# A change to a kernel

A Trainium2 kernel in Tile. Each change is traced through the code before it is run; then its result is given, and at the end why.

## The inputs

From the reference program:

~~~python
D_MODEL = 1024
BATCH = 1
SEQ = 512
DEPTH = 2
N_MIXERS = 2
N_SSD_LAYERS = (DEPTH + N_MIXERS - 1) // N_MIXERS
N_LRU_LAYERS = DEPTH // N_MIXERS
SSD_EXPAND = 2
SSD_D_INNER = SSD_EXPAND * D_MODEL
SSD_HEADDIM = 64
SSD_HEADS = SSD_D_INNER // SSD_HEADDIM
SSD_GROUPS = 4
SSD_HPG = SSD_HEADS // SSD_GROUPS
SSD_D_STATE = 128
SSD_CONV = 4
SSD_CHUNK = 128
SSD_CONV_DIM = SSD_D_INNER + 2 * SSD_GROUPS * SSD_D_STATE
SSD_IN_DIM = SSD_D_INNER + SSD_CONV_DIM + SSD_HEADS
LRU_WIDTH = 1280
LRU_HEADS = 10
LRU_BLOCK = LRU_WIDTH // LRU_HEADS
LRU_CONV = 4
LRU_C = 8.0
D_FF = 4 * D_MODEL
FFN_CONV = 3
EPS = 1e-6
N_EVEN = (DEPTH + 1) // 2
N_ODD = DEPTH // 2
HGRN_DIM = D_MODEL // 2
HGRN_HEAD_DIM = 128
HGRN_HEADS = HGRN_DIM // HGRN_HEAD_DIM
HGRN_CHUNK = 64
S5_DIM = D_MODEL - HGRN_DIM
S5_GROUP = 16
S5_GROUPS = S5_DIM // S5_GROUP
S5_STATE = 64
S5_DT_MIN = 1e-3
S5_DT_MAX = 1e-1
EVEN_IN = 4 * HGRN_DIM + S5_DIM
MLA_HEADS = 8
MLA_Q_RANK = 384
MLA_KV_RANK = 256
def setup_inputs(seed=0):
    out = dict(first_inputs(seed))
    for name, value in second_inputs(seed + 1).items():
        if name != "x":
            out[name + "_2"] = value
    return out
def setup_inputs(seed=0):
    import zlib
    import numpy as np
    out = dict(_drawn_inputs(seed))
    spreads = {}
    factors = {'ssd_conv_b': 3.292,
     'lru_b_gx': 8.0,
     'lru_b_ga': 8.0,
     'lru_b_out': 3.267,
     'ffn_conv_b': 3.815,
     'norm_mix_g_2': 6.161,
     'norm_ffn_g_2': 5.36,
     'final_norm_g_2': 8.309,
     'hgrn_lb_logits_2': 3.295,
     'hgrn_norm_g_2': 8.0,
     's5_a_re_2': 64.0,
     's5_a_im_2': 64.0,
     's5_log_dt_2': 64.0,
     's5_b_re_2': 64.0,
     's5_b_im_2': 64.0,
     's5_c_re_2': 64.0,
     's5_c_im_2': 64.0,
     's5_b_glu_2': 46.584,
     'mla_q_norm_g_2': 8.0,
     'mla_kv_norm_g_2': 8.0,
     'ffn_conv_b_2': 7.817}
    for name, (base, spread) in spreads.items():
        noise = np.random.default_rng([zlib.crc32(name.encode()), seed]).standard_normal(out[name].shape)
        drawn = base * np.exp(spread * noise) if base else spread * noise
        out[name] = __import__('jax').numpy.asarray(drawn.astype(out[name].dtype))
    for name, factor in factors.items():
        out[name] = (out[name] * factor).astype(out[name].dtype)
    return out
~~~

## The kernel

This version passes the check below. Parts that the changes do not touch are left out, as marked.

~~~python
import numpy as np
import concourse.bass as bass
import concourse.tile as tile
from concourse import mybir
from concourse.masks import make_identity
F32 = mybir.dt.float32
F32R = mybir.dt.float32r
I32 = mybir.dt.int32
AF = mybir.ActivationFunctionType
ALU = mybir.AluOpType
AX = mybir.AxisListType
PSUM = bass.MemoryType.PSUM
DRAM = bass.MemoryType.DRAM
P = 128
T = 512
KD = 8
EPS = 1e-6
FF1 = 32
FF2 = 22
def _cols(v):
    return np.ascontiguousarray(v.reshape(-1, P).T)
def _blocks(w):
    k, m = w.shape
    return w.reshape(k // P, P, m // P, P).transpose(0, 2, 1, 3)
def _pad_cols(w, m):
    return np.concatenate([w, np.zeros((w.shape[0], m - w.shape[1]), w.dtype)], 1)
def _chunks(w, order, per):
    b = _blocks(w)
    ks = np.array([k for k, _ in order])
    js = np.array([j for _, j in order])
    g = b[ks, js]
    n = len(order) // per
    return np.ascontiguousarray(
        g.reshape(n, per, P, P).transpose(0, 2, 1, 3).reshape(n, P, per * P))
def _up(w, js):
    kt = w.shape[0] // P
    return _chunks(w, [(k, j) for j in js for k in range(kt)], kt)
def _down(w, groups):
    return _chunks(w, [(k, j) for ks in groups for j in range(w.shape[1] // P) for k in ks], 8)
def _by_channel(n):
    return np.arange(n).reshape(-1, 8, 16).transpose(0, 2, 1).reshape(-1)
def _groups(*sizes):
    out, k = [], 0
    for n in sizes:
        out.append(tuple(range(k, k + n)))
        k += n
    return out
G_SSD = _groups(4, 4, 4, 2, 2)
G_LRU = _groups(4, 4, 2)
G_EVEN = [(4, 5, 6, 7), (0, 1), (2, 3)]
G_MLA = _groups(4, 2, 2)
G_FF = {FF1: _groups(*(4,) * 7, 2, 2), FF2: _groups(*(4,) * 5, 2)}
N_CHUNKS = (41 + 16) + (20 + 3 + 10) + 2 * 96 + 2 * 66 + (20 + 2 + 8) + (6 + 4 + 6 + 8)
class Vec:
    def __init__(self):
        self.at, self.parts, self.n = {}, [], 0
    def add(self, name, a):
        self.at[name] = (self.n, a.shape[1])
        self.parts.append(a)
        self.n += a.shape[1]
def layout(i):
    out, v = {}, Vec()
    def bc(a):
        return np.broadcast_to(a.reshape(1, -1), (P, a.size))
    for l in range(2):
# ... lines 66 to 96 left out
    def two(a, b):
        return np.concatenate([a, b], 0)
# ... lines 99 to 108 left out
    out["freq"] = np.ascontiguousarray(np.tile(f.astype(np.float32), 4).reshape(P, 1))
    return out, v.at
def weights(i, used):
# ... lines 112 to 126 left out
    parts.update(lin=lin, lg=lg, lout=_down(i["lru_w_out"][0], G_LRU))
    bc = _by_channel(512)
    w = i["even_w_in_2"][0]
    w = np.concatenate([w[:, :2048], w[:, 2048 + bc]], 1)
    kj = [(k, j) for j in range(16, 20) for k in range(KD)]
    kj += [(k, j) for k in range(KD) for j in range(8, 12)]
    for h in range(4):
        kj += [(k, j) for j in (4 + h, h, 12 + h) for k in range(KD)]
    wo = i["even_w_out_2"][0]
    wo = np.concatenate([wo[:512], wo[512 + bc]], 0)
    parts.update(ein=_chunks(w, kj, 8), glu=_down(i["s5_w_glu_2"][0][bc][:, bc], _groups(4)),
                 eout=_down(wo, G_EVEN))
    w = i["odd_w_in_2"][0]
# ... lines 140 to 161 left out
class Pool:
    def __init__(self, pool, allocs):
        self.pool, self.allocs = pool, allocs
    def tile(self, shape, dt, name, tag=None, bufs=None):
        kw = {k: v for k, v in (("tag", tag), ("bufs", bufs)) if v is not None}
        t = self.pool.tile(shape, dt, name=name, **kw)
        if tag is not None:
            self.allocs.setdefault((id(self), tag), []).append(t.tensor.name)
        return t
class Chunk:
    def __init__(self, halves):
        self.halves = halves
    def blk(self, n):
        hi, lo = self.halves[n // 4]
        s = slice((n % 4) * P, (n % 4) * P + P)
        return hi[:, s], lo[:, s]
class Weights:
    def __init__(self, c, ap):
        self.c, self.ap, self.n = c, ap, ap.shape[0]
        self.used, self.count, self.halves, self.raw = [], {}, [], None
        self.look, self.plan, self.done = 2, ("av",), 0
    def load(self):
        c, i = self.c, self.done // 2
        m = min(2, self.n - i)
        self.raw = c.wraw.tile([P, 2, 1024], F32, name="raw", tag="raw")
        if i:
            c.nc.sync.dma_start(self.raw[:, :m], self.ap[i:i + m].rearrange("j p f -> p j f"))
    def load_half(self, h):
        s = slice((h % 2) * T, (h % 2) * T + T)
        self.c.nc.sync.dma_start(self.raw[:, h // 2, s], self.ap[h // 2][:, s])
    def _half(self):
# ... lines 193 to 197 left out
        hi = c.wsp.tile([P, T], F32R, name="wh", tag="wh")
        lo = c.wsp.tile([P, T], F32R, name="wl", tag="wl")
# ... lines 200 to 207 left out
    def ahead(self, n):
        while self.done < min(n, 2 * self.n):
            self._half()
    def next(self, name):
        i = len(self.used)
        self.used.append((name, self.count.get(name, 0)))
        self.count[name] = self.count.get(name, 0) + 1
        self.ahead(2 * i + 2 + self.look)
        return Chunk(self.halves[2 * i:2 * i + 2])
class Flow:
    def __init__(self):
        self.t, self.q, self.n = 0.0, [], 0
    def spawn(self, gen, prio, delay=0.0, cond=None):
        self.q.append([prio, self.n, gen, self.t + delay, cond])
        self.n += 1
    def run(self):
        while self.q:
            ok = [e for e in self.q if e[4] is None or e[4]()]
            now = [e for e in ok if e[3] <= self.t]
            if not now:
                self.t = min(e[3] for e in ok)
                continue
            e = min(now, key=lambda v: (v[0], v[1]))
            try:
                r = next(e[2])
            except StopIteration:
                self.q.remove(e)
                continue
            self.t += r[0]
            e[3] = self.t + r[1]
            e[4] = r[2] if len(r) > 2 else None
def build(tc, nc, aps, at, stages):
# ... lines 240 to 243 left out
    with ExitStack() as st:
        def pool(name, bufs=1, space=None, **kw):
            if space is not None:
                kw["space"] = space
            return Pool(st.enter_context(tc.tile_pool(name=name, bufs=bufs, **kw)), c.allocs)
# ... lines 249 to 256 left out
        V, A, G, PE = nc.vector, nc.scalar, nc.gpsimd, nc.tensor
        W = Weights(c, aps["w"])
        nv = aps["vec"].shape[1]
        vec = const.tile([P, nv], F32, name="vec")
        x = [main.tile([P, T], F32, name=f"x{k}") for k in range(KD)]
# ... lines 262 to 271 left out
        def vc(name, j=0, n=1):
            o, m = at[name]
            assert j + n <= m
            return vec[:, o + j:o + j + n]
        ones = const.tile([P, P], F32, name="ones")
        G.memset(ones, 1.0)
        ident = const.tile([P, P], F32, name="ident")
        make_identity(nc, ident)
        epsb = const.tile([P, 1], F32, name="epsb")
        G.memset(epsb, EPS)
        eps4 = const.tile([P, 1], F32, name="eps4")
        G.memset(eps4, 4 * EPS)
        FINE = True
        HALF = (slice(0, 256), slice(256, 512))
        FULL = slice(0, T)
        def tmp(name, w=T, dt=F32):
            return wk.tile([P, w], dt, name=name, tag="t")
        def mmps(tag="mm"):
            if tag == "mm":
                return mmpool.tile([P, T], F32, name=tag, tag=tag)
            return c.ps.tile([P, T], F32, name=tag, tag=tag, bufs=c.psb[tag])
        def tt(o, a, b, op=ALU.mult, eng=None):
            (eng or V).tensor_tensor(o, a, b, op=op)
        def mm3(ps, w, xx, first, last):
            (wh, wl), (xh, xl) = w, xx
            PE.matmul(ps, lhsT=wh, rhs=xh, start=first, stop=False)
            PE.matmul(ps, lhsT=wh, rhs=xl, start=False, stop=False)
            PE.matmul(ps, lhsT=wl, rhs=xh, start=False, stop=last)
        def cut(xx, sl):
            return xx[0][:, sl], xx[1][:, sl]
        def proj(ps, ch, xs, k0=0):
            n = len(xs)
            for k in range(n):
                mm3(ps, ch.blk(k0 + k), xs[k], k == 0, k == n - 1)
        def split_to(hi, lo, src, eng=None):
            A.copy(hi, src)
            tt(lo, src, hi.bitcast(F32), ALU.subtract, eng=eng)
            return hi, lo
        def split(pl, src, name, bufs=1, eng=None):
            return split_to(pl.tile([P, T], F32R, name=name + "h", tag=name + "h", bufs=bufs),
                            pl.tile([P, T], F32R, name=name + "l", tag=name + "l", bufs=bufs), src, eng)
        def split_in(src, k):
            return split_to(main.tile([P, T], F32R, name=f"xh{k}", tag=f"xh{k}"),
                            main.tile([P, T], F32R, name=f"xl{k}", tag=f"xl{k}"), src)
        def add_square(s, t, k, sl=FULL, eng=None):
            if k == 0:
                A.activation(s[:, sl], t[:, sl], AF.Square)
            else:
                q = tmp("sq")
                A.activation(q[:, sl], t[:, sl], AF.Square)
                tt(s[:, sl], s[:, sl], q[:, sl], ALU.add, eng=eng)
        def log_exp():
            tc.keep_in_program_order(A.preload_act_table_set("natural_log_exp_and_others"))
        def inv_rms(r, s, n, sl=FULL, eps=None, load=True, fine=False):
            if load:
                log_exp()
            ps = mmps("ax")
            PE.matmul(ps[:, sl], lhsT=ones, rhs=s[:, sl], start=True, stop=True)
            A.activation(r[:, sl], ps[:, sl], AF.Ln, scale=1.0 / n, bias=epsb if eps is None else eps)
            A.activation(r[:, sl], r[:, sl], AF.Exp, scale=-0.5)
# ... lines 332 to 337 left out
        def new_s():
            return rpool.tile([P, T], F32, name="S", tag="S")
        def new_r():
            return rpool.tile([P, T], F32, name="R", tag="R")
        def rstd(tiles, n, eps=None, eng=None, r=None):
            s, r = new_s(), new_r() if r is None else r
            for k, t in enumerate(tiles):
                add_square(s, t, k, eng=eng)
            inv_rms(r, s, n, eps=eps, fine=FINE)
            return r
        class Entry:
            def __init__(self, gain):
                self.gain, self.xs, self.s, self.r = gain, [None] * KD, new_s(), None
                self.squared = False
            def put(self, k, sl=FULL, square=True):
                gk = vc(self.gain, k)
                if self.xs[k] is None:
                    self.xs[k] = (main.tile([P, T], F32R, name=f"xh{k}", tag=f"xh{k}"),
                                  main.tile([P, T], F32R, name=f"xl{k}", tag=f"xl{k}"))
                hi, lo = self.xs[k]
                self.last = A.activation(hi[:, sl], x[k][:, sl], AF.Identity, scale=gk)
                V.scalar_tensor_tensor(lo[:, sl], x[k][:, sl], gk, hi[:, sl].bitcast(F32),
                                       op0=ALU.mult, op1=ALU.subtract)
                if square:
                    add_square(self.s, x[k], k, sl, eng=G)
                    self.squared = True
            def norm(self, load=True):
                if self.r is None:
                    if not self.squared:
                        with tc.issue_after(self.last.ins):
                            for k in range(KD):
                                add_square(self.s, x[k], k)
                    self.r = new_r()
                    inv_rms(self.r, self.s, KD * P, load=load, fine=FINE)
                return self.r
# ... lines 373 to 385 left out
        def copy_first(a, ps, j):
            A.copy(a, ps)
        def drain(gen):
            for _ in gen:
                pass
        def post_end(name, hs, acc, gpost, nxt, units, xo=None):
# ... lines 392 to 396 left out
            chs = [W.next(name) for _ in range(n)]
            s, r = new_s(), new_r()
            def dn(j, h):
                sl = HALF[h]
                ps = mmps(c.dn)
                for k in range(n):
                    mm3(ps[:, sl], chs[j // per].blk((j % per) * n + k), cut(hs[k], sl), k == 0, k == n - 1)
                tt(acc[j][:, sl], ps[:, sl], acc[j][:, sl], ALU.add)
                add_square(s, acc[j], j, sl)
            def newx(k, h):
                sl = HALF[h]
                t = tmp("nx")
                tt(t[:, sl], acc[k][:, sl], r[:, sl], eng=G)
                V.scalar_tensor_tensor(x[k][:, sl], t[:, sl], vc(gpost, k), (xo or x)[k][:, sl],
                                       op0=ALU.mult, op1=ALU.add)
                nxt.put(k, sl)
            for j in range(KD):
                dn(j, 0)
            for j in range(3):
                dn(j, 1)
            inv_rms(r, s, KD * P, HALF[0], load=False)
            for j in range(3, KD):
                dn(j, 1)
            for k in range(KD):
                newx(k, 0)
            uc = [W.next(u) for u in units]
            up = [mmps() for _ in units]
            for k in range(KD):
                for u, ps in zip(uc, up):
                    mm3(ps[:, HALF[0]], u.blk(k), cut(nxt.xs[k], HALF[0]), k == 0, k == KD - 1)
                if k == 1:
                    inv_rms(r, s, KD * P, HALF[1], load=False)
            for k in range(KD):
                newx(k, 1)
            for u, ps in zip(uc, up):
                for k in range(KD):
                    mm3(ps[:, HALF[1]], u.blk(k), cut(nxt.xs[k], HALF[1]), k == 0, k == KD - 1)
            W.look = 2
            return up
        def res_end(name, hs, nxt):
            n = len(hs)
            per = 8 // n
            for j in range(KD):
                if j % per == 0:
                    ch = W.next(name)
                ps = mmps(c.dn)
                proj(ps, ch, hs, k0=(j % per) * n)
                tt(x[j], ps, x[j], ALU.add)
                nxt.put(j)
            return []
        def final_end(name, hs):
# ... lines 448 to 454 left out
            def dn(j, h):
                sl = HALF[h]
                ps = mmps(c.dn)
                for k in range(n):
                    mm3(ps[:, sl], chs[j // per].blk((j % per) * n + k), cut(hs[k], sl), k == 0, k == n - 1)
                tt(x[j][:, sl], ps[:, sl], x[j][:, sl], ALU.add)
                add_square(s, x[j], j, sl)
            def outs(h):
                sl = HALF[h]
                for k in range(0, KD, 2):
                    o = tmp("o").rearrange("p (j t) -> p j t", j=2)
                    for j in range(2):
                        V.scalar_tensor_tensor(o[:, j], x[k + j][:, sl], vc("final", k + j), r[:, sl],
                                               op0=ALU.mult, op1=ALU.mult)
                    nc.sync.dma_start(aps["out"][:, k:k + 2, sl], o)
            for j in range(KD):
                dn(j, 0)
            for j in range(3):
                dn(j, 1)
            inv_rms(r, s, KD * P, HALF[0], load=False)
            for j in range(3, KD):
                dn(j, 1)
            outs(0)
            inv_rms(r, s, KD * P, HALF[1], load=False)
            outs(1)
        def conv(name, src, nt, w, b):
            o = tmp(name)
            A.activation(o, src[:, nt - 1:], AF.Identity, scale=w[nt - 1], bias=b)
            for j in range(nt - 1):
                V.scalar_tensor_tensor(o, src[:, j:j + T], w[j], o, op0=ALU.mult, op1=ALU.add)
            return o
        def padded(name, nt):
            t = tmp(name, nt - 1 + T)
            G.memset(t[:, :nt - 1], 0.0)
            return t
# ... lines 490 to 505 left out
        def warm_up():
            ps = mmps("ax")
            for _ in range(11):
                PE.matmul(ps[:, :P], lhsT=ones, rhs=ones, start=True, stop=True)
        def token_major(pl, r):
            pt = mmps("ax")
            for q in range(4):
                PE.transpose(pt[:, q * 32:q * 32 + 32], r[:32, q * P:q * P + P], ident[:32, :32])
            rt = pl.tile([P, 4], F32, name="rt")
            V.tensor_copy(rt, pt[:, :P].rearrange("p (q e) -> p q e", e=32)[:, :, 0])
            return rt
        def ssd(pl, ent, pre, fin):
            NT = 24
            acc = x
            xs = ent.xs
            kept = dram.tile([P, KD, T], F32, name="kept")
            warm_up()
            U = pl.tile([P, P], F32, name="U")
            G.affine_select(U, ones, pattern=[[1, P]], base=0, channel_multiplier=-1,
                            compare_op=ALU.is_ge, fill=0.0)
            Lf = pl.tile([P, P], F32, name="Lf")
            G.affine_select(Lf, ones, pattern=[[-1, P]], base=0, channel_multiplier=1,
                            compare_op=ALU.is_gt, fill=0.0)
            L = pl.tile([P, P], F32R, name="L")
            V.tensor_copy(L, Lf)
            cwh = pl.tile([P, 5 * NT], F32, name="cwh")
            V.tensor_scalar(cwh, vc("scw", 0, 5 * NT), 0.5, None, op0=ALU.mult)
            def sm(name, dt=F32, w=P):
                return pl.tile([P, w], dt, name=name)
            dt, da, dtdec, etot = sm("dt"), sm("da"), sm("dtdec"), sm("etot")
            dah, dal = sm("dah", F32R), sm("dal", F32R)
            ecsh = pl.tile([32, T], F32R, name="ecsh")
            ecsl = pl.tile([32, T], F32R, name="ecsl")
            flow = Flow()
            st_ = Ctx()
            st_.quads, st_.downs, st_.normed = 0, 0, 0
            R, sums = [None], {}
            def dts(dtT):
                pt = mmps("ax")
                for q in range(4):
                    PE.transpose(pt[:, q * 32:q * 32 + 32], dtT[:, q * P:q * P + P], ident[:32, :32])
                v = tmp("dtv", P)
                tt(v.rearrange("p (q h) -> p q h", q=4), pt[:, :P].rearrange("p (q h) -> p q h", q=4),
                   vc("dtb", 0, 32).unsqueeze(1).to_broadcast([P, 4, 32]), ALU.add)
                softplus(dt, v, P)
                ea = tmp("ea", 32)
                A.activation(ea, vc("alog", 0, 32), AF.Exp)
                V.scalar_tensor_tensor(da.rearrange("p (q h) -> p q h", q=4),
                                       dt.rearrange("p (q h) -> p q h", q=4), -1.0,
                                       ea.unsqueeze(1).to_broadcast([P, 4, 32]), op0=ALU.mult, op1=ALU.mult)
                V.tensor_copy(dah, da)
                tt(dal, da, dah.bitcast(F32), ALU.subtract)
                yield 0.5, 8.0
                pd = mmps("ax")
                PE.matmul(pd[:, :P], lhsT=Lf, rhs=da, start=True, stop=True)
                PE.matmul(pd[:, P:2 * P], lhsT=ones, rhs=da, start=True, stop=True)
                dec = tmp("dec", P)
                A.activation(dec, pd[:, :P], AF.Exp)
                tt(dtdec, dt, dec)
                A.activation(etot, pd[:, P:2 * P], AF.Exp)
                pc = mmps("ax")
                for q in range(4):
                    PE.matmul(pc[:32, q * P:q * P + P], lhsT=da[:, q * 32:q * 32 + 32], rhs=U,
                              start=True, stop=True)
                ecs = tmp("ecs")
                A.activation(ecs[:32], pc[:32], AF.Exp)
                A.copy(ecsh, ecs[:32])
                tt(ecsl, ecs[:32], ecsh.bitcast(F32), ALU.subtract)
                yield 1.3, 0.0
            def pad_in(ps):
                pad = padded("cp", 4)
                tt(pad[:, 3:], ps, R[0])
                return pad
            def conv_silu(pad, ch, name, bufs):
                w = [cwh[:, t * NT + ch:t * NT + ch + 1] for t in range(5)]
                o = conv("co", pad, 4, w[:4], w[4])
                th = tmp("th")
                A.activation(th, o, AF.Tanh)
                y = pl.tile([P, T], F32, name=name, tag=name, bufs=bufs)
                V.scalar_tensor_tensor(y, th, 1.0, o, op0=ALU.add, op1=ALU.mult)
                return y
            def b3(a, n, m):
                return a.unsqueeze(2).to_broadcast([P, n, m])
            def bcs(g, B, C, out):
# ... lines 590 to 592 left out
                Bt = pl.tile([P, T], F32, name="Bt", tag="Bt", bufs=2)
                A.copy(Bt, pb)
                pcb = mmps("ax")
                for q in range(4):
                    s = slice(q * P, q * P + P)
                    PE.matmul(pcb[:, s], lhsT=B[:, s], rhs=C[:, s], start=True, stop=True)
                cbm = pl.tile([P, T], F32, name="cbm", tag="cbm", bufs=2)
                tt(cbm.rearrange("p (q l) -> p q l", q=4), pcb.rearrange("p (q l) -> p q l", q=4),
                   U.unsqueeze(1).to_broadcast([P, 4, P]))
                selr = pl.tile([32, 8, 64], F32R, name="selr", tag="selr", bufs=2)
# ... lines 603 to 607 left out
            def core(g, qd, bc, xc, zs, gated):
                Bt, cbm, C, selr = bc
                xdt = pl.tile([P, 4, 256], F32, name="xdt", tag="xdt", bufs=2)
                xdd = tmp("xdd"), tmp("xdd")
                for q2 in range(2):
                    px = mmps("ax")
                    for q in range(2):
                        for j in range(2):
                            PE.transpose(px[:, (2 * q + j) * P:(2 * q + j) * P + P],
                                         xc[j][:, (2 * q2 + q) * P:(2 * q2 + q) * P + P], ident)
                    p4 = px.rearrange("p (q h e) -> p q h e", q=2, h=4)
                    def hd(a):
                        a = a.rearrange("p (q h) -> p q h", q=4)[:, 2 * q2:2 * q2 + 2]
                        return a[:, :, 8 * g + 4 * qd:8 * g + 4 * qd + 4].unsqueeze(3).to_broadcast([P, 2, 4, 64])
                    tt(xdt[:, 2 * q2:2 * q2 + 2].rearrange("p q (h e) -> p q h e", h=4), p4, hd(dt))
                    tt(xdd[q2].rearrange("p (q h e) -> p q h e", q=2, h=4), p4, hd(dtdec))
                yield 1.2, 2.0
                def seg(q):
                    h0 = q * 32 + 8 * g + 4 * qd
                    pg = mmps("ax")
                    for n, d in enumerate((dah, dal)):
# ... lines 629 to 640 left out
                ent_ = pl.tile([P, 3, 256], F32, name="ent", tag="ent", bufs=2)
                for q in range(3):
# ... lines 643 to 645 left out
                    PE.matmul(d, lhsT=Bt[:, q * P:q * P + P], rhs=xdd[q // 2][:, (q % 2) * 256:(q % 2) * 256 + 256],
                              start=True, stop=True)
                    if q == 0:
                        A.copy(ent_[:, 0], d)
                    else:
                        hs_ = slice(q * 32 + 8 * g + 4 * qd, q * 32 + 8 * g + 4 * qd + 4)
                        tt(ent_[:, q].rearrange("p (h e) -> p h e", h=4),
                           ent_[:, q - 1].rearrange("p (h e) -> p h e", h=4), b3(etot[:, hs_], 4, 64))
# ... lines 654 to 658 left out
                for q in range(4):
                    for e in range(4):
                        PE.matmul(py[e // 2][64 * (e % 2):64 * (e % 2) + 64, q * P:q * P + P],
                                  lhsT=xdt[:, q, e * 64:e * 64 + 64], rhs=sc[q][:, e * P:e * P + P],
                                  start=True, stop=True)
                    if q < 2:
                        sc.append(seg(q + 2))
                    yield 1.4, 0.5
                for jj in range(2):
                    j = 2 * qd + jj
                    ch = 4 * g + j
                    po = mmps("ax")
                    for q in range(1, 4):
                        s = slice(q * P, q * P + P)
                        PE.matmul(po[:, s], lhsT=ent_[:, q - 1, jj * P:jj * P + P], rhs=C[:, s], start=True, stop=True)
                    pe = mmps("ax")
                    PE.matmul(pe[:, P:], lhsT=selr[:, j * P:j * P + P], rhs=ecsh[:, P:], start=True, stop=False)
                    PE.matmul(pe[:, P:], lhsT=selr[:, j * P:j * P + P], rhs=ecsl[:, P:], start=False, stop=True)
                    be = tmp("be")
                    A.copy(be[:, P:], pe[:, P:])
                    tt(be[:, P:], po[:, P:], be[:, P:])
                    y = tmp("yy")
                    V.scalar_tensor_tensor(y, xc[jj], vc("sd", ch), py[jj], op0=ALU.mult, op1=ALU.add)
                    tt(y[:, P:], y[:, P:], be[:, P:], ALU.add)
                    tt(zs[jj], y, zs[jj])
                    if j == 0:
                        sums[g] = new_s()
                    add_square(sums[g], zs[jj], j)
                    gated.append(zs[jj])
                    yield 1.0, 0.0
                st_.quads += 1
                if qd == 0:
                    return
                rg = new_r()
                yield 0.0, 8.0
                inv_rms(rg, sums[g], 4 * P, eps=eps4)
                yield 0.9, 4.0, lambda: st_.downs >= g
                hs = []
                for j in range(4):
                    n = tmp("yn")
                    V.scalar_tensor_tensor(n, gated[j], vc("snorm", 4 * g + j), rg, op0=ALU.mult, op1=ALU.mult)
                    hs.append(split(pl, n, "hs", bufs=4, eng=G if g < 3 else None))
                st_.normed += 1
                yield 0.9, 0.0
                if g < 3:
                    def dn():
                        for n, d in enumerate(down("sout", hs, acc, copy_first if g == 0 else None)):
                            yield d + ((lambda: st_.quads == 8) if g == 2 and n == 2 else None,)
                        st_.downs += 1
                    flow.spawn(dn(), 5, 6.0)
                else:
                    drain(down("sout", hs[:2], acc))
                    st_.hs = hs[2:]
            def unit(tag="mm"):
                ps = mmps(tag)
                proj(ps, W.next("sin"), xs)
                return ps
            def dense():
                pd = unit()
                pre = [unit(), unit()]
                R[0] = ent.norm()
                pre += [unit("y"), unit("y")]
                dtT = pl.tile([32, T], F32, name="dtT", tag="xdt", bufs=2)
                tt(dtT, pd[:32], R[0][:32])
                flow.spawn(dts(dtT), 0, 24.0)
                yield 26.0, 0.0
                pre = [pad_in(ps) for ps in pre]
                def one():
                    if pre:
                        return pre.pop(0), 0.0
                    return pad_in(unit()), 5.2
                for k in range(KD):
                    nc.sync.dma_start(kept[:, k], x[k])
                for g in range(4):
                    ps, d = one()
                    B = conv_silu(ps, 16 + g, "B", 1)
                    yield d, 0.0
                    ps, d = one()
                    C = conv_silu(ps, 20 + g, "C", 2)
                    bc, gated = [], []
                    flow.spawn(bcs(g, B, C, bc), 0, 9.0)
                    yield d, 0.0
                    for qd in range(2):
                        n = 2 * g + qd
                        yield 0.0, 0.0, lambda: st_.quads >= n - 1 and st_.normed >= g - 1 + qd
                        xc, zs = [], []
                        for j in range(2):
                            ps, d = one()
                            xc.append(conv_silu(ps, 4 * g + 2 * qd + j, "xc", 5))
                            yield d, 0.0
                        for j in range(2):
                            ps, d = unit(), 5.2
                            z = tmp("z")
                            tt(z, ps, R[0])
                            th = tmp("th")
                            A.activation(th, z, AF.Tanh, scale=0.5)
                            zt = pl.tile([P, T], F32, name="zs", tag="zs", bufs=7)
                            V.scalar_tensor_tensor(zt, th, 1.0, z, op0=ALU.add, op1=ALU.mult)
                            zs.append(zt)
                            yield d, 0.0
                        flow.spawn(core(g, qd, bc, xc, zs, gated), 0, 4.0)
            flow.spawn(dense(), 3)
            flow.run()
            xo = []
            for k in range(KD):
                t = pl.tile([P, T], F32, name="xo", tag="zs" if k < 7 else "xc", bufs=7 if k < 7 else 5)
                nc.scalar.dma_start(t, kept[:, k])
                xo.append(t)
            return fin("sout", st_.hs, acc, "norm_mix_post0", xo)
        def lru(pl, ent, pre, fin):
            acc = [pl.tile([P, T], F32, name=f"acc{j}") for j in range(KD)]
            NH = 10
            xs = ent.xs
            flow = Flow()
            pre = list(pre)
            def more(n):
                for _ in range(n):
                    ps = mmps("ax")
                    proj(ps, W.next("lin"), xs)
                    pre.append(ps)
            more(1)
            r = ent.norm()
            more(2)
            psp, nsp = pl.tile([P, NH], F32, name="psp"), pl.tile([P, NH], F32, name="nsp")
# ... lines 783 to 785 left out
            lneg, lcb = pl.tile([P, 3 * NH], F32, name="lneg"), pl.tile([P, NH], F32, name="lcb")
# ... lines 787 to 793 left out
            hb = pl.tile([P, 2 * NH], F32, name="hb")
            V.tensor_scalar(hb, vc("lbg", 0, 2 * NH), 0.5, None, op0=ALU.mult)
            hseq, held, done = {}, [None], [0]
            def unit():
                if pre:
                    return pre.pop(0)
                ps = mmps()
                proj(ps, W.next("lin"), xs)
                return ps
            def gates(pair, xb, xbs):
                hold = []
                for h in pair:
                    if h % 4 == 0:
                        held[0] = W.next("lg")
                    for n in range(2):
                        ps = mmps("ax")
                        mm3(ps, held[0].blk(2 * (h % 4) + n), xbs[h], True, True)
                        gt = tmp("gt")
                        A.activation(gt, ps, AF.Tanh, scale=0.5, bias=hb[:, NH * n + h:NH * n + h + 1])
# ... lines 813 to 824 left out
                for n, h in enumerate(pair):
# ... lines 826 to 828 left out
                    hh = pl.tile([P, T], F32, name=f"h{h}")
# ... lines 830 to 833 left out
            def dense():
                for p in range(0, NH, 2):
                    xb, xbs = {}, {}
                    yield 0.0, 0.0, lambda: done[0] >= p // 2 - 1
                    for h in (p, p + 1):
                        ps = unit()
                        pad = tmp("cp", 3 + T)
                        G.tensor_copy(pad[:, :3], lneg[:, 3 * h:3 * h + 3])
                        tt(pad[:, 3:], ps, r)
                        o = conv("co", pad, 4, [vc("lcw", NH * t_ + h) for t_ in range(4)], lcb[:, h:h + 1])
                        xb[h], xbs[h] = o, split(pl, o, "xb", bufs=4)
                        yield 5.2, 0.0
                    flow.spawn(gates((p, p + 1), xb, xbs), 0, 9.0)
                prev = None
                for q, grp in enumerate((range(4), range(4, 8), range(8, 10))):
                    hs = []
                    for h in grp:
                        ps = unit()
                        t = tmp("t")
                        tt(t, ps, r)
                        A.activation(t, t, AF.Gelu_apprx_tanh, bias=vc("lbin", h))
                        yield 5.2, 0.0, lambda: h in hseq
                        tt(t, t, hseq[h])
                        hs.append(split(pl, t, "hs", bufs=7))
                    if prev is not None:
                        yield from down("lout", prev, acc, bias_first if q == 1 else None)
                    prev = hs
                held[0] = prev
            def bias_first(a, ps, j):
                A.activation(a, ps, AF.Identity, bias=vc("lbout", j))
            flow.spawn(dense(), 3)
            flow.run()
            return fin("lout", held[0], acc, "norm_mix_post1")
        TWOPI = 2.0 * np.pi
        MAGIC = 1.5 * 2.0 ** 23
        def parts_2pi():
            left, out = TWOPI, []
            for _ in range(3):
                e = np.floor(np.log2(left)) - 7
                p = np.floor(left / 2.0 ** e) * 2.0 ** e
                out.append(float(p))
                left -= p
            return out + [float(left)]
        def sincos(sin, cos, ang, k):
            V.tensor_scalar(k, ang, 1.0 / TWOPI, MAGIC, op0=ALU.mult, op1=ALU.add)
            V.tensor_scalar(k, k, MAGIC, None, op0=ALU.subtract)
            for p in parts_2pi():
                V.scalar_tensor_tensor(ang, k, -p, ang, op0=ALU.mult, op1=ALU.add)
            PI = float(np.nextafter(np.float32(np.pi), np.float32(0)))
            V.tensor_scalar(ang, ang, PI, -PI, op0=ALU.min, op1=ALU.max)
            A.activation(sin, ang, AF.Sin)
            A.activation(k, ang, AF.Sin, scale=0.5)
            tt(k, k, k)
            V.tensor_scalar(cos, k, -2.0, 1.0, op0=ALU.mult, op1=ALU.add)
        NG = 32
        s5t = dram.tile([4, P, 4608], F32, name="s5t")
        kpad = dram.tile([NG, 16, 240], F32, name="kpad")
        def s5_tables(pl):
            def sm(name, w=NG):
                return pl.tile([P, w], F32, name=name)
# ... lines 894 to 917 left out
            def n_(a, n):
                return a[:, n * NG:(n + 1) * NG]
# ... lines 920 to 923 left out
            def cmul(orr, oi, xr, xi, yr, yi, u, w, eng=None):
                tt(u, xr, yr, eng=eng)
                tt(w, xi, yi, eng=eng)
                tt(orr, u, w, ALU.subtract, eng=eng)
                tt(u, xr, yi, eng=eng)
                tt(w, xi, yr, eng=eng)
                tt(oi, u, w, ALU.add, eng=eng)
# ... lines 931 to 973 left out
            def v3(a):
                return a.rearrange("p (g h) -> p g h", g=8)
            for m in range(4):
                gs = slice(8 * m, 8 * m + 8)
                def big(name, w, bufs=1):
                    return pl.tile([P, w], F32, name=name, tag=name, bufs=bufs)
                def b3(a, n):
                    return a[:, gs].unsqueeze(2).to_broadcast([P, 8, n])
                bc = tmp("bc")
                nc.scalar.dma_start(bc, aps["s5bc"][m])
                B, B2, C, C2 = (bc[:, n * P:n * P + P] for n in range(4))
                bb, bb2, u = (big(n, P) for n in ("bb", "bb2", "bu"))
                tt(v3(bb), v3(B), b3(cre, 16))
# ... lines 987 to 998 left out
                def pw4(a, nn):
                    return (a.rearrange("p (n g) -> p g n", g=NG)[:, gs].unsqueeze(3)
                            .to_broadcast([P, 8, nn, 16]))
                def f4(a, nn):
                    return v3(a).unsqueeze(2).to_broadcast([P, 8, nn, 16])
                def r4(a, nn):
                    return a[:, :8 * nn * 16].rearrange("p (g n h) -> p g n h", g=8, n=nn)
                H, W_ = big("HD", 1152), big("W_", 1152)
# ... lines 1007 to 1020 left out
                D, W_ = big("HD", 1152), big("W_", 1152)
# ... lines 1022 to 1030 left out
                for g in range(8):
                    a_, q_ = 32 * (g % 4), (g // 4) * P
                    PE.matmul(pk[a_:a_ + 32, q_:q_ + P], lhsT=bbp[:, g], rhs=D3[:, g, :P], start=True, stop=True)
                ks = tmp("ks", 256)
                A.copy(ks, pk[:, :256])
# ... lines 1036 to 1061 left out
        def even(pl, ent, pre, fin):
            def sm(name, w):
                return pl.tile([P, w], F32, name=name)
            pre, xs = list(pre), ent.xs
            while len(pre) < 4:
                ps = mmps("mm" if len(pre) < 3 else "ax")
                proj(ps, W.next("ein"), xs)
# ... lines 1069 to 1092 left out
            ud = dram.tile([4, P, 8, 64], F32, name="ud")
            yd = dram.tile([4, P, 8, 64], F32, name="yd")
            def by_channel(d, m):
                return d[m].rearrange("(j h) g c -> (h g) j c", j=8)
            hs, z, ys, sent = [None] * 4, [None] * 4, [None] * 4, [0]
            live, ready, ph = [0], [False], [0, 0, 0]
            def v3(a):
                return a.rearrange("p (g h) -> p g h", g=8)
            def unit():
                if pre:
                    return pre.pop(0)
                ps = mmps()
                proj(ps, W.next("ein"), xs)
                return ps
            vt = [pl.tile([P, T], F32, name=f"v{q}") for q in range(4)]
            def dense():
                for m in range(4):
                    ps = unit()
                    uj = tmp("uj")
                    tt(uj.rearrange("p (j c) -> p j c", j=8), ps.rearrange("p (c j) -> p j c", j=8),
                       r.rearrange("p (c j) -> p j c", j=8))
                    nc.sync.dma_start(by_channel(ud, m), uj.rearrange("p (j c) -> p j c", j=8))
                    yield 0.0 if m < 3 else 20.8, 0.0
                    flow.spawn(s5(m), 1, 8.0)
                pv = [mmps("mm" if q < 3 else "ax") for q in range(4)]
                for kk in range(4):
                    ch = W.next("ein")
                    for k2 in range(2):
                        k = 2 * kk + k2
                        wh, wl = ch.halves[k2]
                        for q in range(4):
                            xh, xl = cut(xs[k], slice(q * P, q * P + P))
                            PE.matmul(pv[q], lhsT=xh, rhs=wh, start=k == 0, stop=False)
                            PE.matmul(pv[q], lhsT=xl, rhs=wh, start=False, stop=False)
                            PE.matmul(pv[q], lhsT=xh, rhs=wl, start=False, stop=k == KD - 1)
                    if kk < 3:
                        yield 5.2, 0.0
                rt = token_major(pl, r)
                for q in range(4):
                    A.activation(vt[q], pv[q], AF.Identity, scale=rt[:, q:q + 1])
                yield 5.2, 0.0
                for h in range(4):
                    yield 0.0, 0.0, lambda: live[0] < 2
                    live[0] += 1
                    t = []
                    for n in range(3):
                        ps = unit()
                        p = pl.tile([P, T], F32, name=f"pr{n}", tag=f"pr{n}", bufs=2)
                        tt(p, ps, r)
                        t.append(p)
                        if n == 0:
                            gate(h, p)
                        yield 5.2, 0.0
                    flow.spawn(head(h, *t), 0, 3.0)
                ready[0] = True
            keys = {}
            def gate(h, f):
# ... lines 1150 to 1162 left out
                kd = pl.tile([P, T], F32, name="kd", tag="kd", bufs=2)
# ... lines 1164 to 1168 left out
            def head(h, f, q, g):
# ... lines 1170 to 1183 left out
                at_ = pl.tile([P, T], F32, name="att", tag="att", bufs=1)
# ... lines 1185 to 1190 left out
                st = pl.tile([P, 7, P], F32, name="st", tag="st", bufs=2)
# ... lines 1192 to 1224 left out
            def s5(m):
                yield 0.0, 0.0, lambda: ph[0] >= m and ph[2] >= m - 1
                W1 = pl.tile([P, 1024], F32, name="sE", tag="sE", bufs=1)
                nc.sync.dma_start(W1, s5t[m][:, :1024])
                up = pl.tile([P, 8, 64], F32, name="up", tag="up", bufs=2)
                nc.sync.dma_start(up, ud[m])
                yield 0.0, 4.0, lambda: ph[1] >= m
                W2 = pl.tile([P, 1536], F32, name="sR", tag="sR", bufs=1)
# ... lines 1233 to 1238 left out
                X = tmp("X")
                A.copy(X, pX)
                yield 1.8, 2.0, lambda: ph[2] >= m
                W3 = pl.tile([P, 2048], F32, name="sD", tag="sD", bufs=1)
# ... lines 1243 to 1245 left out
                def swapped(a):
                    p = mmps("ax")
                    PE.matmul(p, lhsT=swap, rhs=a, start=True, stop=True)
                    return p
# ... lines 1250 to 1282 left out
                z[m] = pl.tile([P, T], F32, name=f"z{m}")
# ... lines 1284 to 1302 left out
                def dn():
                    yield from down("eout", ys, x)
                    sent[0] = 4
# ... lines 1306 to 1309 left out
        def mla(pl, ent, pre, fin):
            SC = 192 ** -0.5
            xs = ent.xs
            flow = Flow()
            def keep(name, w=T, dt=F32, tag=None, bufs=1):
                return pl.tile([P, w], dt, name=name, tag=tag or name, bufs=bufs)
            posi = wk.tile([P, T], I32, name="posi", tag="t")
# ... lines 1317 to 1336 left out
            def unit():
                ps = mmps()
                proj(ps, W.next("oin"), xs)
                if r[0] is None:
                    r[0] = ent.norm()
                return ps
            def down_in(g, n, out):
                for k in range(n):
                    ps = unit()
                    t = tmp("lat")
                    tt(t, ps, r[0])
                    out.append(t)
            def lat_norm(g, out):
                n = len(out)
                rr = rstd(out, n * P, r=keep("r" + g))
                sp = []
                for k, t in enumerate(out):
                    gk = vc(g, k)
                    hi, lo = keep(f"{g}h{k}", dt=F32R), keep(f"{g}l{k}", dt=F32R)
                    A.activation(hi, t, AF.Identity, scale=gk)
                    V.scalar_tensor_tensor(lo, t, gk, hi.bitcast(F32), op0=ALU.mult, op1=ALU.subtract)
                    sp.append((hi, lo))
                return sp, rr
            def rotary(t, o):
                p = mmps("ax")
                PE.matmul(p, lhsT=perm, rhs=t, start=True, stop=True)
                u = tmp("ru")
                tt(u, p, sinT)
                tt(o, t, cosT, eng=G)
                tt(o, o, u, ALU.add)
# ... lines 1367 to 1369 left out
            def latent_out(state, name, sp, rr, tag, bufs):
                if state[0] is None or state[2] == state[1]:
                    state[0], state[2] = W.next(name), 0
                ps = mmps()
                proj(ps, state[0], sp, k0=state[2] * len(sp))
                state[2] += 1
                o = keep(tag, tag=tag, bufs=bufs)
                tt(o, ps, rr)
                return o
            def dense():
                lkv, lq = [], []
                for k in range(2):
                    ps = unit()
                    t = tmp("lat")
                    tt(t, ps, r[0])
                    lkv.append(t)
                    yield 5.2, 0.0
                for k in range(3):
                    ps = unit()
                    t = tmp("lat")
                    tt(t, ps, r[0])
                    lq.append(t)
                    if k == 0:
                        ckv, rkv = lat_norm("kvng", lkv)
                    yield 5.2, 0.0
                ps = unit()
                t = tmp("kr")
                tt(t, ps, r[0])
                cq, rq = lat_norm("qng", lq)
                yield 5.2, 0.0
                rt = token_major(pl, rkv)
                ch = [W.next("ukv"), W.next("ukv")]
                for hf in range(2):
                    for q in range(4):
                        b = slice(q * P, q * P + P)
                        ps = mmps()
                        for k in range(2):
                            (xh, xl), (wh, wl) = ckv[k], ch[k].halves[hf]
                            PE.matmul(ps, lhsT=xh[:, b], rhs=wh, start=k == 0, stop=False)
                            PE.matmul(ps, lhsT=xl[:, b], rhs=wh, start=False, stop=False)
                            PE.matmul(ps, lhsT=xh[:, b], rhs=wl, start=False, stop=k == 1)
                        A.activation(vt[q][:, hf * T:hf * T + T], ps, AF.Identity, scale=rt[:, q:q + 1])
                        yield 1.3, 0.0
                    if hf == 0:
                        rotary(t, kr)
                sq, sk = [None, 2, 0], [None, 4, 0]
                for hp in range(4):
                    yield 0.0, 0.0, lambda: live[0] < 2
                    qr = latent_out(sq, "uq", cq, rq, "qr", 1)
                    yield 2.0, 0.0
                    for e in range(2):
                        qn = latent_out(sq, "uq", cq, rq, "qn", 3)
                        yield 2.0, 0.0
                        kn = latent_out(sk, "ukv", ckv, rkv, "kn", 3)
                        yield 1.3, 0.0
                        if e == 0:
                            qrr = keep("qrr", tag="qrr", bufs=2)
                            rotary(qr, qrr)
                        live[0] += 1
                        flow.spawn(attend(2 * hp + e, qn, qrr, kn), 0, 2.0)
                        yield 0.0, 0.0, lambda: live[0] < 3
# ... lines 1431 to 1448 left out
                def turn(i, p):
                    n = (i + 1) * P
                    pt = mmps("ax")
                    for j in range(i + 1):
                        PE.transpose(pt[:, j * P:j * P + P], p[:, j * P:j * P + P], ident)
                    A.copy(p[:, :n], pt[:, :n])
                def values(i, p):
                    if not po:
                        po.append(mmps("ax"))
                    for j in range(i + 1):
                        PE.matmul(po[0][:, i * P:i * P + P], lhsT=vt[j][:, h * P:h * P + P],
                                  rhs=p[:, j * P:j * P + P], start=j == 0, stop=j == i)
# ... lines 1461 to 1485 left out
        def ffn(pl, ent, pre, fin, n, side=None):
            l, block = n % 2, 1 + n // 2
            if block == 1:
                nb, cw, cb = FF1, f"fcw{l}", f"fcb{l}"
                acc = [pl.tile([P, T], F32, name=f"acc{j}") for j in range(KD)]
# ... lines 1491 to 1495 left out
            def convd(ps, ch, nm):
                pad = padded("p" + nm, 3)
                tt(pad[:, 2:], ps, r)
                return conv("c" + nm, pad, 3, [vc(cw, t * nch + ch) for t in range(3)], vc(cb, ch))
            def step():
                if side is not None:
                    next(side, None)
            def unit(tag="mm", now=True):
                ps = mmps(tag)
                proj(ps, W.next(f"up{n}"), xs)
                if now:
                    step()
                return ps
# ... lines 1509 to 1541 left out
        GAIN = {"ssd": "norm_mix_pre0", "ffn0": "norm_ffn_pre0", "lru": "norm_mix_pre1", "ffn1": "norm_ffn_pre1",
                "even": "norm_mix_g_20", "ffn2": "norm_ffn_g_20", "mla": "norm_mix_g_21", "ffn3": "norm_ffn_g_21"}
        UNITS = {"ffn2": ["up2"] * 3, "ffn0": ["up0"] * 3, "lru": ["lin"] * 3, "ffn1": ["up1"] * 3, "even": ["ein"] * 3}
        BANKS = {"ssd": dict(ax=3, y=2), "lru": dict(ax=5), "even": dict(ax=5), "mla": dict(ax=5)}
        PLAN = {"lru": ("vg",)}
        ent, pre = Entry(GAIN[stages[0]]), []
# ... lines 1548 to 1551 left out
        for n, s in enumerate(stages):
            nxt = Entry(GAIN[stages[n + 1]]) if n + 1 < len(stages) else None
            def fin(name, hs, acc=None, gpost=None, xo=None):
                if acc is not None:
                    return post_end(name, hs, acc, gpost, nxt, UNITS[stages[n + 1]], xo)
                if nxt is not None:
                    return res_end(name, hs, nxt)
                return final_end(name, hs)
# ... lines 1560 to 1562 left out
            with tc.tile_pool(name=s, bufs=1, reuse_waits="tile") as sb, \
                    tc.tile_pool(name=s + "ps", bufs=1, space=PSUM, reuse_waits="tile") as ps:
# ... lines 1565 to 1573 left out
def in_order(tc, nc, allocs):
    first = {}
    for i in nc.cur_bb.bb.instructions:
        for o in i.outs:
            if isinstance(o, mybir.BassSymbolicTensorAccessPattern):
                first.setdefault(o.bass_ap.tensor.name, i)
    for names in allocs.values():
        w = [first[n] for n in names if n in first]
        for a, b in zip(w[:-1], w[1:]):
            tc.add_manual_dep(b, a.name, mybir.DependencyInfo(
                mybir.DependencyClass.NoSync, mybir.DependencyReason.DATA), reason="buffers in order")
STAGES = ("ssd", "ffn0", "lru", "ffn1", "even", "ffn2", "mla", "ffn3")
def kernel(**inputs):
# ... lines 1587 to 1591 left out
    aps = {n: nc.dram_tensor(n, a.shape, mybir.dt.from_np(a.dtype), kind="ExternalInput").ap()
           for n, a in arrays.items()}
    aps["w"] = nc.dram_tensor("w", (N_CHUNKS, P, 1024), F32, kind="ExternalInput").ap()
    aps["out"] = nc.dram_tensor("out", (P, KD, T), F32, kind="ExternalOutput").ap()
# ... lines 1596 to 1602 left out
~~~

## The check

Each version is built for the chip and then run in the instruction-level simulator with its race detector on. The run must end, and the outputs must be finite and agree with the reference within bounds. A version can fail by a data race, a semaphore race, a deadlock, NaN or inf, wrong values, a read of memory that it has not written, or a refusal by the build. The simulator fills memory that was never written with NaN and refuses most reads of bytes that still belong to an earlier tile. Tile gives a tile its slot at its first write; tiles of one tag take their slots in the order in which the code first writes them, while other ready work may be reordered; a deadlock over slots is found when the kernel is built.

## Change 1, to the kernel above

~~~diff
--- before.py
+++ after.py
@@ -409,7 +409,7 @@
                 tt(t[:, sl], acc[k][:, sl], r[:, sl], eng=G)
                 V.scalar_tensor_tensor(x[k][:, sl], t[:, sl], vc(gpost, k), (xo or x)[k][:, sl],
                                        op0=ALU.mult, op1=ALU.add)
-                nxt.put(k, sl)
+                nxt.put(k, sl, square=False)
             for j in range(KD):
                 dn(j, 0)
             for j in range(3):
@@ -538,7 +538,7 @@
             ecsl = pl.tile([32, T], F32R, name="ecsl")
             flow = Flow()
             st_ = Ctx()
-            st_.quads, st_.downs, st_.normed = 0, 0, 0
+            st_.quads, st_.downs, st_.normed, st_.dts = 0, 0, 0, False
             R, sums = [None], {}
             def dts(dtT):
                 pt = mmps("ax")
@@ -571,6 +571,7 @@
                 A.activation(ecs[:32], pc[:32], AF.Exp)
                 A.copy(ecsh, ecs[:32])
                 tt(ecsl, ecs[:32], ecsh.bitcast(F32), ALU.subtract)
+                st_.dts = True
                 yield 1.3, 0.0
             def pad_in(ps):
                 pad = padded("cp", 4)
@@ -720,9 +721,9 @@
                 pre += [unit("y"), unit("y")]
                 dtT = pl.tile([32, T], F32, name="dtT", tag="xdt", bufs=2)
                 tt(dtT, pd[:32], R[0][:32])
-                flow.spawn(dts(dtT), 0, 24.0)
+                pre = [pad_in(ps) for ps in pre]
+                flow.spawn(dts(dtT), 0, 30.0)
                 yield 26.0, 0.0
-                pre = [pad_in(ps) for ps in pre]
                 def one():
                     if pre:
                         return pre.pop(0), 0.0
@@ -756,7 +757,7 @@
                             V.scalar_tensor_tensor(zt, th, 1.0, z, op0=ALU.add, op1=ALU.mult)
                             zs.append(zt)
                             yield d, 0.0
-                        flow.spawn(core(g, qd, bc, xc, zs, gated), 0, 4.0)
+                        flow.spawn(core(g, qd, bc, xc, zs, gated), 0, 4.0, lambda: st_.dts)
             flow.spawn(dense(), 3)
             flow.run()
             xo = []
~~~

### Trace

1. The hunks in order.
- `newx` in `post_end`: `nxt.put(k, sl, square=False)`. Touches the next entry's `s` (tag `S`) and the `sq` tiles (tag `t`).
- `st_.dts = False` is added, a Python flag that exists only while code is emitted.
- `dts` sets `st_.dts = True` after `tt(ecsl, ...)`.
- `dense` of `ssd`: the four `pad_in` calls move before the spawn and the yield, and the spawn delay goes from 24.0 to 30.0. Touches four `cp` tiles (tag `t`), the `mm`/`y` banks and `dtT` (tag `xdt`).
- `core` is spawned with the condition `lambda: st_.dts`.

2. Who now writes `nxt.s`? With `square=False`, `self.squared` stays False, so `norm` runs `add_square(self.s, x[k], k)` for k = 0..7. k = 0 writes all 512 columns by `A.activation(s[:, sl], ...)`. For k = 1..7, `sq` is written by A and added by V. The matmul in `inv_rms` reads `s` afterwards. Every column is written before it is read, provided consumers go through `norm`.

3. Does `norm` see the right x? In `lru`, `acc` is separate tiles, and `r = ent.norm()` follows one `more(1)`. `x` was last written by `newx(k, 1)` and is next written in that stage's own `post_end`. `ffn` with `block == 1` also has its own `acc`. `even` writes `x` in `down("eout", ys, x)`, which needs normalized data. The norm calls of `ffn` and `even` lie in unprinted lines. `ffn2`, `mla` and `ffn3` follow `res_end` or an unprinted end; the printed `res_end` keeps `nxt.put(j)` with squares. The sum is the same one, taken over whole rows instead of halves.

4. Can `issue_after(self.last.ins)` make a cycle? `self.last` is the Activation write of `hi` for k = 7, second half. The block adds an edge only to later Activation instructions, the squares. That write waits on `x[7]`, hence on `r` of `post_end`, and on nothing that `norm` produces. The up-matmuls emitted between need only `hi`/`lo`. No cycle.

5. Slots of tag `S`: `nxt.s` is now first written after `post_end` has finished with its `s`, instead of beside it. Its tile() call precedes that `s` in both versions, and its first write came after `s`'s first write before as well. The order of first writes among printed `S` tiles is unchanged: no printed line takes another `S` between `newx` and `norm`. `post_end` takes 14 fewer `sq` tiles; `norm` takes 7, each freed by its add. Pressure falls.

6. The legality of the moved operations: `tt` defaults to VectorE, with SBUF operands all starting at partition 0. Square is an ACTIVATE. Nothing touches PSUM from GpSimd.

7. Flow by hand in `ssd`. At t = 0 `dense` emits the pads, spawns `dts` at 30 and yields 26. At 26: B, C (`bcs` spawned for 35) and two `xc` come from `pre` at zero cost. The first z gives t = 31.2. `dts`, priority 0, then runs its first half: t = 31.7, next at 39.7. The second z gives 36.9. `bcs` starts, then `dense` spawns `core` four later. The next unit costs 5.2, so `dts` finishes its second half around 42.

8. Does `core` read `dt`, `dtdec`, `etot`, `dah`, `ecsh` before they are written? Its body starts only when `st_.dts` holds, and that is set after all those writes have been emitted. Tile then orders the reads. `bcs` now may be emitted before the second half of `dts`; its printed lines read `B`, `C`, `U` and write `Bt`, `cbm`. How `selr` is filled is unprinted, so that stays open without a printed conflict.

9. Could `Flow.run` find `ok` empty while `core` waits? `dts` carries no condition on either step, so it stays in `ok` until the flag is set. Later cores see True at once. For n = 0 and 1 `dense` waits on `quads >= -1` and `0`, both true.

10. Does the moved `pad_in` starve a ring? Four `cp` tiles were live together before, since the same list built them. They depend on `R[0]`, set above, and free two `mm` and two `y` banks earlier. `dtv` and `ea` are now first written later, after the convolution tiles, whose readers are emitted already and need nothing from `dts`. `dtT` holds one of two `xdt` slots until the transposes in `dts`, emitted before any `core`. The first `core` takes the other slot; the second takes the one `dtT` has left.

11. Table sets: `norm` calls `inv_rms` with `load=True` by default, so Ln and Exp are preceded by their preload. The Squares sit before that.

12. Weighing: no printed line gives a fault. The riskiest new access is the late read of `x` by the squares in `norm`, closed by `r = ent.norm()` before any write of `x` in the printed `lru`; the reordered `dts` is closed by `lambda: st_.dts`. The residual risk is the unprinted use in `ffn`, `even` and `bcs`. The forecast is that the version passes.

Verdict before the run: it passes the check (chance of passing: 85 in 100).

### Result

The version passed the check.

## Why change 1 passed

A near version read memory that it had not written, or went out of bounds:

~~~text
RuntimeError: Attempt to read data for sbuf tensor dtdec_187 (id: 48) accessed memory that's uninitialized
~~~

From that version to this one:

~~~diff
--- before.py
+++ after.py
@@ -410,5 +410,5 @@
                 V.scalar_tensor_tensor(x[k][:, sl], t[:, sl], vc(gpost, k), (xo or x)[k][:, sl],
                                        op0=ALU.mult, op1=ALU.add)
-                nxt.put(k, sl)
+                nxt.put(k, sl, square=False)
             for j in range(KD):
                 dn(j, 0)
@@ -539,7 +539,6 @@
             flow = Flow()
             st_ = Ctx()
-            st_.quads, st_.downs, st_.normed = 0, 0, 0
+            st_.quads, st_.downs, st_.normed, st_.dts = 0, 0, 0, False
             R, sums = [None], {}
-            DTS = 42.0
             def dts(dtT):
                 pt = mmps("ax")
@@ -573,4 +572,5 @@
                 A.copy(ecsh, ecs[:32])
                 tt(ecsl, ecs[:32], ecsh.bitcast(F32), ALU.subtract)
+                st_.dts = True
                 yield 1.3, 0.0
             def pad_in(ps):
@@ -723,5 +723,5 @@
                 tt(dtT, pd[:32], R[0][:32])
                 pre = [pad_in(ps) for ps in pre]
-                flow.spawn(dts(dtT), 0, DTS)
+                flow.spawn(dts(dtT), 0, 30.0)
                 yield 26.0, 0.0
                 def one():
@@ -758,5 +758,5 @@
                             zs.append(zt)
                             yield d, 0.0
-                        flow.spawn(core(g, qd, bc, xc, zs, gated), 0, 4.0)
+                        flow.spawn(core(g, qd, bc, xc, zs, gated), 0, 4.0, lambda: st_.dts)
             flow.spawn(dense(), 3)
             flow.run()
~~~

The easiest place to break is emission order in `ssd`. `core` reads `hd(dtdec)`, and only the second half of `dts` writes it, by `tt(dtdec, dt, dec)`. Tile takes dependencies from the code order, so a read emitted before that write has no writer to wait for.

The near version shows this: its message names `dtdec_187` as uninitialized. There `dts` became ready at `DTS = 42.0` and paused 8.0 between halves, so its second half was due at 50 or later. `core` was due at 36.4 + 4.0 = 40.4 plus the unprinted cost of `bcs`. The message names `dtdec`, not `dt`, which `core` uses first, so the first half had likely been emitted.

Here `lambda: st_.dts` holds every `core` until `st_.dts = True`, which follows the last write in `dts`. The delay 30.0 also helps: the second half is due at 39.7 against at least 40.9 for `core`, and `dts`, spawned earlier, wins the tie at equal priority. So the delay alone likely orders them too (not run); the flag makes it independent of costs.

The deciding rule, no read of unwritten bytes, comes from the check and the message. `square=False` is safe because `norm` tests `self.squared` and squares all eight `x` tiles before `inv_rms`.

On a chip. No chip run of this version is shown, and a pass in the simulator leaves that open.

The trace in hindsight. The forecast was right. Steps 7 to 9 decided it: the flag is set after every write in `dts`, and `dts` itself has no condition, so `Flow.run` always has something to pick. Recounted, 36.9 + 5.2 gives 42.1 for the second half of `dts`, plus the cost of `bcs`, which step 7 leaves out because its lines are partly unprinted. Step 7 does not note that the delay 30.0 already puts `dts` ahead of `core`. Steps 3 and 8 left the norm calls of `ffn` and `even` and the filling of `selr` to unprinted lines; the pass settles those for the simulator.

To carry over. When a change moves the delay of a generator that writes tables, walk the flow clock to the first reader and check that a condition, not only a delay, holds that reader until the last write has been emitted.
